# A change to a kernel

A Trainium2 kernel in raw Bass. Each change is traced through the code before it is run; then its result is given, and at the end why.

## The inputs

From the reference program:

~~~python
D_MODEL = 1024
BATCH = 1
SEQ = 512
DEPTH = 2
HEAD_DIM = 64
N_GROUPS = 4
GROUP_WIDTH = D_MODEL // N_GROUPS
D_MIX = N_GROUPS * GROUP_WIDTH
A_Q_HEADS = GROUP_WIDTH // HEAD_DIM
A_KV_HEADS = 2
D_Q_HEADS = GROUP_WIDTH // HEAD_DIM
D_KV_HEADS = 2
B_HEADS = GROUP_WIDTH // HEAD_DIM
C_HEADS = GROUP_WIDTH // HEAD_DIM
CONV_WIDTH = 3
WINDOW = 128
BLOCK = 128
GRID_W = 64
AXIS_DIM = HEAD_DIM // 2
ROPE_THETA = 10000.0
D_FF = 4 * D_MODEL
LN_EPS = 1e-5
RMS_EPS = 1e-6
DN_ALPHA = (2 * DEPTH) ** 0.25
DN_BETA = (8 * DEPTH) ** -0.25
NEG_INF = -1e30
SPLIT_SIZES = (
    A_Q_HEADS * HEAD_DIM, A_KV_HEADS * HEAD_DIM, A_KV_HEADS * HEAD_DIM,
    GROUP_WIDTH, GROUP_WIDTH, GROUP_WIDTH,
    GROUP_WIDTH,
    D_Q_HEADS * HEAD_DIM, D_KV_HEADS * HEAD_DIM, D_KV_HEADS * HEAD_DIM,
)
D_IN_PROJ = 2048
kernel_name = 'hymba_style_hybrid_encoder'
_drawn_inputs = setup_inputs
def setup_inputs(seed: int = 0) -> dict:
    key = jax.random.key(seed)
    ks = jax.random.split(key, 16)
    f32 = jnp.float32
    nrm = lambda k, shape: jax.random.normal(k, shape, dtype=f32)
    return {
        'x': nrm(ks[0], (BATCH, SEQ, D_MODEL)),
        'ln_in_g': 1.0 + 0.02 * nrm(ks[1], (D_MODEL,)),
        'ln_in_b': 0.02 * nrm(ks[2], (D_MODEL,)),
        'w_in': nrm(ks[3], (DEPTH, D_MODEL, D_IN_PROJ)) * D_MODEL ** -0.5,
        'conv_w': nrm(ks[4], (DEPTH, CONV_WIDTH, GROUP_WIDTH)) * CONV_WIDTH ** -0.5,
        'sink': 0.5 * nrm(ks[5], (DEPTH, A_Q_HEADS)),
        'qn_g': 1.0 + 0.02 * nrm(ks[6], (DEPTH, HEAD_DIM)),
        'kn_g': 1.0 + 0.02 * nrm(ks[7], (DEPTH, HEAD_DIM)),
        'grp_g': 1.0 + 0.02 * nrm(ks[8], (DEPTH, D_MIX)),
        'w_out': nrm(ks[9], (DEPTH, D_MIX, D_MODEL)) * (D_MIX ** -0.5) * DN_BETA,
        'ln1_g': 1.0 + 0.02 * nrm(ks[10], (DEPTH, D_MODEL)),
        'ln1_b': 0.02 * nrm(ks[11], (DEPTH, D_MODEL)),
        'w1': nrm(ks[12], (DEPTH, D_MODEL, D_FF)) * (D_MODEL ** -0.5) * DN_BETA,
        'w2': nrm(ks[13], (DEPTH, D_FF, D_MODEL)) * (D_FF ** -0.5) * DN_BETA,
        'ln2_g': 1.0 + 0.02 * nrm(ks[14], (DEPTH, D_MODEL)),
        'ln2_b': 0.02 * nrm(ks[15], (DEPTH, D_MODEL)),
    }
def setup_inputs(seed=0):
    import zlib
    import numpy as np
    out = dict(_drawn_inputs(seed))
    spreads = {}
    factors = {'sink': 8.0, 'qn_g': 8.0, 'kn_g': 8.0, 'grp_g': 5.751}
    for name, (base, spread) in spreads.items():
        noise = np.random.default_rng([zlib.crc32(name.encode()), seed]).standard_normal(out[name].shape)
        drawn = base * np.exp(spread * noise) if base else spread * noise
        out[name] = __import__('jax').numpy.asarray(drawn.astype(out[name].dtype))
    for name, factor in factors.items():
        out[name] = (out[name] * factor).astype(out[name].dtype)
    return out
~~~

## The kernel

This version passes the check below. Parts that the changes do not touch are left out, as marked.

~~~python
import math
from contextlib import ExitStack
import numpy as np
import concourse.bass as bass
from concourse import mybir
F32 = mybir.dt.float32
F32R = mybir.dt.float32r
ALU = mybir.AluOpType
ACT = mybir.ActivationFunctionType
AX_X = mybir.AxisListType.X
P = 128
D_MODEL = 1024
SEQ = 512
DEPTH = 2
HEAD_DIM = 64
GROUP = 256
D_FF = 4 * D_MODEL
# ... lines 18 to 21 left out
LN_EPS = 1e-5
RMS_EPS = 1e-6
ALPHA = (2 * DEPTH) ** 0.25
A_HEADS = 4
TOK = SEQ // P
KT = D_MODEL // P
BANK = 512
BLOCK = 2048
RAW = 2
RING = 4
# ... lines 32 to 35 left out
CHUNKS = D_FF // D_MODEL
CHUNK_BLOCKS = 8
MLP0 = IN_BLOCKS + OUT_BLOCKS
BLOCKS = MLP0 + CHUNKS * CHUNK_BLOCKS
MLP_G0 = 48
HALF_TOK = SEQ // 2
HALF_KT = KT // 2
# ... lines 43 to 49 left out
CHUNK_ADDS = 14
LANDED = (MLP0 // RAW + 2 * CHUNKS, MLP0 // RAW + 3 * CHUNKS)
# ... lines 52 to 54 left out
HALF = SEQ // 2 + 1
COL_CONV, COL_GRP, COL_HEADS, COL_SINK = 0, 6, 10, 14
N_COLS = 18
# ... lines 58 to 64 stand in the diff
    conv_step=8, conv_out=2, group_square=4, square_added=2, square_sum=2,
    mix_hi=12, mix_lo=10, fourier_lo=2, square_mean=10, group_rstd=10,
    qk_turned=6, k_hi=4, k_lo=4, dq_copied=2, dq_hi=4, dq_lo=2, dq_moved=32, freq=2, freq_copied=2, mixed=2, sine_copied=2, folded=2, fourier_step=4, fourier_out=2,
    scores=UNITS, biased=16, row_max=UNITS, neg_max=UNITS, sink_exp=16, probs=UNITS, denom=4,
    inv_denom=8, head_out=8, out_square=8, mix_turned=8, prob_turned=UNITS, prob_copied=UNITS, attended=UNITS,
    added=4 * 8 + CHUNKS * CHUNK_ADDS, relu=32, hidden_square=32, hidden_sum=16 * CHUNKS, hidden_hi=12 * CHUNKS, hidden_lo=12 * CHUNKS,
# ... lines 71 to 75 left out
def unit(u):
    qb, j, kv = (u % 16) // 4, (u // 2) % 2, u % 2
    if u >= 16:
        return True, j, kv, qb, 0, TOK
# ... lines 80 to 85 stand in the diff
    return (step - 3) // 2 if step >= 3 and step % 2 else None
def quad_turned_in(step):
# ... lines 88 to 103 left out
def adds_before(k):
    return kind_before(k, "w")
def last_add(k):
    return max([adds_before(i) + 1 for i in range(k) if SIDE[i][0] == "w" and SIDE[i][2:] == SIDE[k][2:]], default=0)
def build(nc, x_in, w_in, cols_in, rows_in, qk_gain_in, rope_in, dist_in, dft_in, head_dft_in, ident_first_in, out):
    ctx = ExitStack()
    with ctx:
        sems = {}
# ... lines 112 to 116 left out
        def place(name, shape, dt=F32, at=None):
            size = 4 * math.prod(shape[1:])
            offset = top[0] if at is None else at
            t = nc.alloc_sbuf_tensor_at(name, list(shape), dt, offset=offset)
            if at is None:
                top[0] += (size + 31) // 32 * 32
                assert top[0] <= nc.sbuf_usable_end, (name, top[0])
            return t, offset
        x, _ = place("x", [P, TOK, D_MODEL])
        h_hi, at_hi = place("h_hi", [P, KT, SEQ], F32R)
        h_lo, at_lo = place("h_lo", [P, KT, SEQ], F32R)
        mix_hi, _ = place("mix_hi", [P, KT, SEQ], F32R, at=at_hi)
        mix_lo, _ = place("mix_lo", [P, KT, SEQ], F32R, at=at_lo)
        w_raw, _ = place("w_raw", [P, RAW, BLOCK])
        w_hi, _ = place("w_hi", [P, RING, BLOCK], F32R)
        w_lo, _ = place("w_lo", [P, RING, BLOCK], F32R)
        hid_hi, at_hid = place("hid_hi", [P, HALF_KT, 7, HALF_TOK], F32R)
        hid_lo, _ = place("hid_lo", [P, HALF_KT, 7, HALF_TOK], F32R)
# ... lines 135 to 145 left out
        ak_twice, _ = place("ak_twice", [P, TOK, GROUP], at=rest[0])
        dq = share("dq", [P, 2, SEQ])
        dq_lo, _ = place("dq_lo", [P, 2, SEQ], F32R, at=rest[0] - 4 * 2 * SEQ)
        dk_twice, _ = place("dk_twice", [P, TOK, GROUP], at=rest[0])
# ... lines 150 to 153 left out
        bz, _ = place("bz", [P, 2, SEQ], F32, at=at_bz)
        stage = share("stage", [P, STAGES, BANK])
        rest[0] = at_bz + 4 * 2 * SEQ
        head_out, _ = place("head_out", [P, 2, GROUP], F32, at=at_bz + 4 * SEQ)
        at_bo = rest[0]
        bo = share("bo", [P, 2, SEQ])
        dq_even, _ = place("dq_even", [P, 2, SEQ], F32R, at=at_bo)
        dk_hi, _ = place("dk_hi", [P, 2, SEQ], F32R, at=at_hid + 4 * TOK * (GROUP + P))
        co, _ = place("co", [P, 2, SEQ], F32, at=at_lo + 4 * 4 * SEQ)
        ak_hi, _ = place("ak_hi", [P, 2, SEQ], F32R, at=at_hi + 4 * 6 * SEQ)
        ak_lo, _ = place("ak_lo", [P, 2, SEQ], F32R, at=at_lo + 4 * 6 * SEQ)
        sqg, _ = place("sqg", [P, 2, SEQ], F32, at=at_y)
# ... lines 166 to 169 left out
        freq, _ = place("freq", [P, 2, BANK], F32, at=at_sqd)
        head_square, _ = place("head_square", [P, GROUP], F32, at=at_sqd)
        sine, _ = place("sine", [P, 2, SEQ - HALF], F32, at=at_sqd + 4 * 2 * BANK)
        rows, at_rows = place("rows", [P, 2 * D_MODEL])
        aq, _ = place("aq", [P, 2, 2, SEQ], F32R, at=at_rows)
        hid_sum, _ = place("hid_sum", [P, 4, HALF_TOK], F32, at=at_rows)
        qk_gain, _ = place("qk_gain", [P, QK])
        cols, _ = place("cols", [P, N_COLS])
        folded = share("folded", [P, TOK, GROUP])
        dist = share("dist", [P, 3 * P])
        dft, _ = place("dft", [P, TOK // 2, SEQ], F32, at=at_third)
        rope, _ = place("rope", [P, 2, TOK, HEAD_DIM], F32, at=at_third + 4 * (TOK // 2) * SEQ)
        head_dft, _ = place("head_dft", [P, 2, P], F32, at=at_third + 4 * ((TOK // 2) * SEQ + 2 * TOK * HEAD_DIM))
        ident_first, _ = place("ident_first", [P, P + 2 * KT])
        ident, first = ident_first[:, 0:P], ident_first[:, P:P + 2 * KT]
        ones, _ = place("ones", [P, 1])
# ... lines 186 to 194 stand in the diff
        qk_r, _ = place("qk_r", [P, TOK, QK_HEADS])
        mean_sq, _ = place("mean_sq", [P, 4, TOK])
        group_r, _ = place("group_r", [P, 4, TOK])
        mx, _ = place("mx", [P, 2])
        neg_mx, _ = place("neg_mx", [P, 2])
        p_sum, _ = place("p_sum", [P, 2, 4])
        sink_e, _ = place("sink_e", [P, 2, 4])
        den, _ = place("den", [P, 2, 4])
        inv, _ = place("inv", [P, 2, 4])
        head_ss, _ = place("head_ss", [P, 2])
# ... lines 205 to 223 left out
        def wait(eng, l, name, n):
            eng.wait_ge(sems[name], at_(l, name, n))
# ... lines 226 to 282 left out
                        sp.wait_ge(sems["w_lo"], operand(l, c, i + 1))
# ... lines 284 to 307 left out
                    sp.wait_ge(sems["w_lo"], operand(l, CHUNKS - 1, T3 + 1))
                    sp.dma_start(w_raw[:, 1, :], w_in[bass.ds((l + 1) * BLOCKS + 1, 1)].rearrange("a p n -> p (a n)")).then_inc(w_landed[1], 16)
                    sp.wait_ge(sems["w_lo"], operand(l, CHUNKS - 1, B21 + 1))
# ... lines 311 to 313 left out
                    sp.wait_ge(sems["normed"], DEPTH * PER_LAYER["normed"] + 2 * t + half + 1)
# ... lines 315 to 318 left out
        def _(pe):
# ... lines 320 to 364 left out
            with pe.Fori(0, DEPTH) as l:
# ... lines 366 to 463 left out
                def side(k):
                    item = SIDE[k]
                    b = bank[6 + k % 2]
                    if k < 2:
                        wait(pe, l, "k_lo", 2 + k + 1)
                    else:
                        before = SIDE[k - 2][0]
                        if before == "s":
                            wait(pe, l, "square_mean", kind_before(k - 2, "s") + 1)
                        else:
                            wait(pe, l, "added", adds_before(k - 2) + 1)
                    if item[0] == "s":
                        g = item[1]
                        wait(pe, l, "square_added", g + 1)
                        for t in range(TOK):
                            last = pe.matmul(b[:, t:t + 1], sqg[:, 0, t * P:(t + 1) * P], ones[:], start=True, stop=True)
                        last.then_inc(sems["square_sum"], 1)
                    elif item[0] == "w":
                        _, g, t, n = item
                        if (t, n) == (0, 0):
                            block_ready(l, IN_BLOCKS + g)
                        if g == 0:
                            wait(pe, l, "mix_lo", 2)
                        elif g == 1:
                            wait(pe, l, "fourier_lo", 2)
                        else:
                            wait(pe, l, "mix_lo", 2 + 4 * (g - 2) + t + 1)
                        for j in range(2):
                            c = 2 * g + j
                            last = three(b[:], mix_hi[:, c, t * P:(t + 1) * P], mix_lo[:, c, t * P:(t + 1) * P],
                                         *w_cols(IN_BLOCKS + g, j, D_MODEL, n * BANK, BANK), j == 0, j == 1)
                        last.then_inc(sems["products"], 1)
# ... lines 496 to 559 left out
                last_sides = list(sides_of(PAIRS))
# ... lines 561 to 570 left out
                def operand_ready(c, i):
                    pe.wait_ge(sems["w_lo"], operand(l, c, i + 1))
                def hidden_tile(c, m):
                    if m % 2 == 0:
                        operand_ready(c, m // 2)
                    for kt in range(KT):
                        last = hidden(m, kt, 0, TOK, kt == 0, kt == KT - 1)
                    last.then_inc(sems["products"], 1)
# ... lines 579 to 588 left out
                def halves(c, last_chunk):
                    def added(n):
                        pe.wait_ge(sems["added"], l * PER_LAYER["added"] + c * CHUNK_ADDS + (32 + n))
                    def hidden_ready(n):
                        pe.wait_ge(sems["hidden_lo"], l * 12 * CHUNKS + c * 12 + n)
                    operand_ready(c, B11)
                    for t in range(2):
                        pe.wait_ge(sems["relu"], l * 32 + c * KT + (6 + t + 1))
# ... lines 597 to 605 left out
                    for a, b, dst, first, n in ((S2, T2, 6, False, 1), (S4, B22, 4, False, 3), (A12, B21, 2, True, None),
                                                (S3, T3, 6, False, 5), (A22, T4, 6, False, 11)):
                        operand_ready(c, b)
                        for t in range(2):
                            if n is not None:
                                added(n + t)
# ... lines 612 to 615 left out
                                half_product(a, b, dst, t, kt, first)
                def hidden_early(m):
# ... lines 618 to 637 stand in the diff
                def chunk(c, last_chunk):
                    for m in range(8):
                        if m in (2, 6, 7):
                            pe.wait_ge(sems["added"], l * PER_LAYER["added"] + c * CHUNK_ADDS + (32 - CHUNK_ADDS + {2: 10, 6: 13, 7: 14}[m]))
                        hidden_tile(c, m)
                    halves(c, last_chunk)
                with pe.Fori(1, CHUNKS - 1) as c:
                    chunk(c, False)
                chunk(CHUNKS - 1, True)
        @block.scalar
        def _(act):
            act.dma_start(ident_first[:], ident_first_in).then_inc(ident_landed, 16)
            def split_part(l, b, part, raw=None):
                c = slice(part * PART, (part + 1) * PART)
                done = act.copy(w_hi[:, b % RING, c], (w_raw[:, b % RAW, :] if raw is None else raw)[:, c])
                done.then_inc(sems["w_hi" if part == PARTS - 1 else "w_hi_part"], 1)
            def split(l, b, released=None):
                act.wait_ge(w_landed[b % RAW], l * (16 * LANDED[b % RAW]) + 16 * (b // RAW + 1))
                if released is not None:
# ... lines 657 to 668 left out
            def split_in_chunk(l, c, i):
                if i in (T1, T2, T3, T4):
                    act.wait_ge(sems["w_sum"], l * (4 * CHUNKS) + c * 4 + ((T1, T2, T3, T4).index(i) + 1))
                elif i in (B22, B21):
                    act.wait_ge(third_landed, l * (48 * CHUNKS) + c * 48 + (16 if i == B22 else 32))
# ... lines 674 to 679 left out
            def split_of_next_chunk(l, c, i):
                if i == 0:
                    act.wait_ge(third_landed, l * (48 * CHUNKS) + c * 48 + 48)
# ... lines 683 to 703 left out
                act.wait_ge(sems["centred"], 2 + half + 1)
                act.copy(rows[:, half * BANK:(half + 1) * BANK], first_row(0, half)[:]).then_inc(first_kept, 1)
            with act.Fori(0, DEPTH) as l:
# ... lines 707 to 744 left out
                def exponents(u):
# ... lines 746 to 748 left out
                    bias = neg_mx[:, u % 2:u % 2 + 1]
                    wait(act, l, "neg_max", u + 1)
                    if in_d:
                        wait(act, l, "prob_turned", u - STAGES + 1)
                        act.activation(stage[:, u % STAGES, 0:n], bank[u % 2][:, 0:n], ACT.Exp, bias=bias,
                                       scale=HEAD_DIM ** -0.5, accum_out=p_sum[:, quad, i:i + 1]).then_inc(sems["probs"], 1)
                    else:
                        head = head_of(j, kv)
                        act.activation(sink_e[:, quad, i:i + 1], cols[:, COL_SINK + head:COL_SINK + head + 1], ACT.Exp,
                                       bias=bias).then_inc(sems["sink_exp"], 1)
                        act.activation(stage[:, u % STAGES, 0:n], stage[:, u % STAGES, 0:n], ACT.Exp, bias=bias,
                                       accum_out=p_sum[:, quad, i:i + 1]).then_inc(sems["probs"], 1)
# ... lines 761 to 787 left out
                def square_head_out(q):
# ... lines 789 to 791 left out
                    act.activation(head_square[:], head_out[:, q % 2, :], ACT.Square,
                                   accum_out=head_ss[:, q % 2:q % 2 + 1]).then_inc(sems["out_square"], 1)
# ... lines 794 to 811 left out
                def stream_high_tile(t):
                    stream_high(l, 1, t, 0)
                    stream_high(l, 1, t, 1)
                for p in range(PAIRS):
# ... lines 816 to 825 left out
                    if quad_turned_in(p) is not None:
# ... lines 827 to 841 left out
                square_head_out(6)
                for u in pair(PAIRS - 1):
# ... lines 844 to 853 stand in the diff
                        if m >= 2:
                            act.wait_ge(sems["hidden_hi"], l * (12 * CHUNKS) + c * 12 + 3 * (m // 2 - 1) + 2)
                            if m % 2 == 0:
                                act.wait_ge(sems["hidden_sum"], l * (16 * CHUNKS) + c * 16 + 4 * (m // 2))
                            else:
                                act.wait_ge(sems["hidden_lo"], l * (12 * CHUNKS) + c * 12 + 3 * (m // 2 - 1) + 2)
                        act.activation(y[:, m % 2, :], bank[m][:], ACT.Relu, scale=ALPHA ** -0.5).then_inc(sems["relu"], 1)
                        act.wait_ge(sems["relu"], l * 32 + c * KT + (m + 1))
                        act.activation(y[:, m % 2, :], y[:, m % 2, :], ACT.Square).then_inc(sems["hidden_square"], 1)
                        act.wait_ge(sems["hidden_square"], l * 32 + c * KT + (m + 1))
# ... lines 864 to 867 left out
                    def sums(i):
                        act.wait_ge(sems["hidden_sum"], l * (16 * CHUNKS) + c * 16 + 4 * (i + 1))
# ... lines 870 to 886 left out
                        for i in range(2):
                            split_of_next_chunk(l, c, i)
# ... lines 889 to 922 stand in the diff
            dve.memset(half_neg[:], -0.5).then_inc(const_set, 1)
            def split(l, b):
                wait(dve, l, "w_hi", b + 1)
                dve.tensor_tensor(w_lo[:, b % RING, :], w_raw[:, b % RAW, :], w_hi[:, b % RING, :].bitcast(F32),
                                  ALU.subtract).then_inc(sems["w_lo"], 1)
            def split_gained_half(l, b, j):
# ... lines 929 to 932 left out
                c, g = slice(j * D_MODEL, (j + 1) * D_MODEL), gain_column(b, j)
                dve.scalar_tensor_tensor(out=w_lo[:, b % RING, c], in0=w_raw[:, b % RAW, c], scalar=cols[:, g:g + 1],
                                         in1=w_hi[:, b % RING, c].bitcast(F32), op0=ALU.mult, op1=ALU.subtract)\
                   .then_inc(sems["w_lo" if j else "gained_lo"], 1)
            def split_in_chunk(l, c, i):
                dve.wait_ge(sems["w_hi"], operand(l, c, i + 1))
                dve.tensor_tensor(w_lo[:, SLOT[i % CHUNK_OPERANDS], :], raw_of(i),
                                  w_hi[:, SLOT[i % CHUNK_OPERANDS], :].bitcast(F32), ALU.subtract).then_inc(sems["w_lo"], 1)
            def sum_weights(l, c, i):
# ... lines 942 to 944 left out
                if i == T1:
                    dve.wait_ge(sems["w_lo"], operand(l, c, B11 + 1))
                    dve.wait_ge(w_landed[1], l * (16 * LANDED[1]) + c * 48 + 16 * (MLP0 // RAW + 3))
                elif i == T2:
                    dve.wait_ge(sems["w_lo"], operand(l, c, T1 + 1))
                    dve.wait_ge(third_landed, l * (48 * CHUNKS) + c * 48 + 16)
                elif i == T3:
                    dve.wait_ge(sems["w_sum"], l * (4 * CHUNKS) + c * 4 + 2)
                else:
                    dve.wait_ge(sems["w_lo"], operand(l, c, T2 + 1))
                    dve.wait_ge(third_landed, l * (48 * CHUNKS) + c * 48 + 32)
                dve.tensor_tensor(dst, a, b, ALU.subtract).then_inc(sems["w_sum"], 1)
            def split_part(l, b, part):
# ... lines 958 to 964 left out
                dve.tensor_tensor(w_lo[:, b % RING, c], raw[:, c], w_hi[:, b % RING, c].bitcast(F32),
                                  ALU.subtract).then_inc(sems["w_lo" if last else "w_lo_part"], 1)
            def row_stats(t, n):
                dve.bn_stats(bn[:, t, n, :], x[:, t, n * BANK:(n + 1) * BANK]).then_inc(sems["stats"], 1)
            def variance(t, stats_done, moments_done, eps=LN_EPS / ALPHA ** 2):
                counted = dve.to_reg(stats_done)
                dve.wait_ge(x_landed[t] if t else x_half_landed[1], 16)
                dve.wait_ge(sems["stats"], counted)
# ... lines 973 to 990 stand in the diff
                                                 op0=ALU.subtract, op1=ALU.mult).then_inc(sems["centred"], 1)
            def scale(k, t):
                dve.wait_ge(sems["rstd"], 4 * k + (t + 1))
                for half in range(2):
                    dve.wait_ge(sems["centred"], 8 * k + (2 * t + half + 1))
                    c = slice(half * BANK, (half + 1) * BANK)
                    dve.scalar_tensor_tensor(out=x[:, t, c], in0=x[:, t, c], scalar=rstd[:, t:t + 1],
# ... lines 998 to 1004 stand in the diff
            def low_half(l, which, t, half):
                wait(dve, l, "h_hi", 8 * which + 2 * t + half + 1)
                src, dst = turned_half(which, t, half)
                dve.tensor_tensor(h_lo[dst], src, h_hi[dst].bitcast(F32), ALU.subtract).then_inc(sems["h_lo"], 1)
            def stream_low(l, which, t):
                low_half(l, which, t, 0)
                low_half(l, which, t, 1)
            def input_stats(t):
                dve.wait_ge(x_landed[t], 16)
                row_stats(t, 0)
                row_stats(t, 1)
                variance(t, 2 * t + 2, t + 1, LN_EPS)
            def first_norm(t):
                def row(which, half):
# ... lines 1019 to 1022 left out
                    return rows[:, half * BANK:(half + 1) * BANK]
                halves = [slice(half * BANK, (half + 1) * BANK) for half in range(2)]
                dve.wait_ge(sems["moments"], t + 1)
                for half, c in enumerate(halves):
                    dve.scalar_tensor_tensor(out=x[:, t, c], in0=x[:, t, c], scalar=moments[:, t, 0:1], in1=row(0, half),
                                             op0=ALU.subtract, op1=ALU.mult).then_inc(sems["centred"], 1)
                dve.wait_ge(sems["rstd"], t + 1)
                for half, c in enumerate(halves):
                    dve.wait_ge(sems["centred"], 2 * t + half + 1)
                    dve.scalar_tensor_tensor(out=x[:, t, c], in0=x[:, t, c], scalar=rstd[:, t:t + 1], in1=row(1, half),
                                             op0=ALU.mult, op1=ALU.add).then_inc(sems["normed"], 1)
# ... lines 1034 to 1047 left out
            with dve.Fori(0, DEPTH) as l:
# ... lines 1049 to 1131 left out
                def mix_low(g, j, src):
                    c = 2 * g + j
                    wait(dve, l, "mix_hi", c + 1)
                    dve.scalar_tensor_tensor(out=mix_lo[:, c, :], in0=src, scalar=cols[:, COL_GRP + c:COL_GRP + c + 1],
                                             in1=mix_hi[:, c, :].bitcast(F32), op0=ALU.mult, op1=ALU.subtract).then_inc(sems["mix_lo"], 1)
                def mean_square(dst, src, done):
                    dve.tensor_scalar(dst, src, ALPHA ** 2 / GROUP, ALPHA ** 2 * RMS_EPS, ALU.mult, ALU.add).then_inc(sems["square_mean"], 1)
                def scale_quad(q):
# ... lines 1140 to 1142 left out
                    if q < 4:
                        dve.tensor_tensor(den[:, b, :], p_sum[:, b, :], sink_e[:, b, :], ALU.add).then_inc(sems["denom"], 1)
# ... lines 1145 to 1151 left out
                    dve.tensor_tensor(head_out[:, b, :].rearrange("p (h d) -> p h d", h=4),
                                      bank[4 + b][:, 0:GROUP].rearrange("p (h d) -> p h d", h=4),
                                      inv[:, b, :].unsqueeze(2).to_broadcast([P, 4, HEAD_DIM]), ALU.mult).then_inc(sems["head_out"], 1)
# ... lines 1155 to 1163 left out
                def row_maximum(u):
# ... lines 1165 to 1170 left out
                    if not in_d:
# ... lines 1172 to 1175 left out
                        dve.scalar_tensor_tensor(out=stage[:, u % STAGES, 0:n], in0=dist[:, d0:d0 + n], scalar=2.0 ** (-8.0 * (head + 1) / A_HEADS),
                                                 in1=bank[u % 2][:, 0:n], op0=ALU.mult, op1=ALU.add).then_inc(sems["biased"], 1)
# ... lines 1178 to 1180 left out
                        dve.tensor_scalar(neg_mx[:, sl], mx[:, sl], cols[:, COL_SINK + head:COL_SINK + head + 1], -1.0,
                                          ALU.max, ALU.mult).then_inc(sems["neg_max"], 1)
                    else:
                        dve.reduce_max(mx[:, sl], bank[u % 2][:, 0:n], AX_X).then_inc(sems["row_max"], 1)
                        wait(dve, l, "row_max", u + 1)
                        dve.tensor_scalar(neg_mx[:, sl], mx[:, sl], -HEAD_DIM ** -0.5, None, ALU.mult).then_inc(sems["neg_max"], 1)
                row_maximum(0)
# ... lines 1188 to 1194 stand in the diff
                        g = item[1]
                        wait(dve, l, "square_sum", g + 1)
                        mean_square(mean_sq[:, g, :], b[:, 0:TOK], g)
                    elif item[0] == "w":
                        _, g, t, n = item
                        wait(dve, l, "products", 16 + adds_before(k) + 1)
                        if n == 0:
                            wait(dve, l, "group_rstd", g + 1 if g < 2 else 2 + 4 * (g - 2) + t + 1)
                        if last_add(k):
                            wait(dve, l, "added", last_add(k))
                        xs = x[:, t, n * BANK:(n + 1) * BANK]
# ... lines 1206 to 1217 stand in the diff
                       .then_inc(sems["k_lo"], 1)
                side(0)
                for ct in range(2):
# ... lines 1221 to 1223 left out
                    dve.tensor_tensor(o[:, SEQ - 1:HALF - 1:-1], cosine[:, 1:HALF - 1], sine[:, ct, :], ALU.add).then_inc(sems["fourier_step"], 1)
                    dve.tensor_copy(o[:, 0:HALF:HALF - 1], cosine[:, 0:HALF:HALF - 1]).then_inc(sems["fourier_out"], 1)
                for p in range(PAIRS):
                    for u in pair(p):
                        if u >= 2:
                            row_maximum(u)
                        if u % 2 == 0:
                            for k in sides_of(p):
                                if SIDE[k][0] == "s":
                                    side(k)
                    for k in sides_of(p):
                        if SIDE[k][0] == "w":
                            side(k)
                    if quad_turned_in(p) is not None:
                        mix_low_quad(quad_turned_in(p))
                    if quad_scaled_in(p) is not None:
# ... lines 1240 to 1242 left out
                    if p == 14:
                        normalise_first(l, 0)
                normalise_first(l, 1)
                mix_low_quad(6)
                scale_quad(7)
                stream_low(l, 1, 0)
# ... lines 1249 to 1261 stand in the diff
                    a21 = y[:, 0, HALF_TOK:SEQ]
                    def hidden_high(n):
                        dve.wait_ge(sems["hidden_hi"], l * (12 * CHUNKS) + c * 12 + n)
                    def first_quarter(i):
                        hidden_high(3 * i + 1)
                        dve.tensor_tensor(hid_lo[:, i, A11, :], quarter[A11], hid_hi[:, i, A11, :].bitcast(F32), ALU.subtract)\
                           .then_inc(sems["hidden_lo"], 1)
                    def other_quarters(i):
                        def sum_(dst, a, b, op, after):
                            if after is not None:
                                dve.wait_ge(sems["hidden_sum"], l * (16 * CHUNKS) + c * 16 + 4 * i + after)
                            dve.tensor_tensor(hid_sum[:, dst - S1, :], a, b, op).then_inc(sems["hidden_sum"], 1)
                        so_far = {k: hid_sum[:, k - S1, :] for k in (S1, S2)}
                        if i:
                            dve.wait_ge(sems["hidden_lo"], l * (12 * CHUNKS) + c * 12 + 3 * i)
                        dve.wait_ge(sems["hidden_square"], l * 32 + c * KT + 2 * i + 2)
                        sum_(S1, a21, quarter[A22], ALU.add, None)
# ... lines 1279 to 1282 left out
                        dve.tensor_tensor(hid_lo[:, i, A12:A22 + 1, :], y[:, 1, :].rearrange("p (a n) -> p a n", a=2),
                                          hid_hi[:, i, A12:A22 + 1, :].bitcast(F32), ALU.subtract).then_inc(sems["hidden_lo"], 1)
                        hidden_high(3 * i + 3)
                        dve.tensor_tensor(hid_lo[:, i, S1:S4 + 1, :], hid_sum[:], hid_hi[:, i, S1:S4 + 1, :].bitcast(F32),
                                          ALU.subtract).then_inc(sems["hidden_lo"], 1)
                    def add(n):
# ... lines 1289 to 1292 left out
                        dve.wait_ge(sems["added"], l * PER_LAYER["added"] + c * CHUNK_ADDS + (32 if before is None else 32 + before + t + 1))
                        xs = x[:, tile + t, half * BANK:(half + 1) * BANK]
                        dve.tensor_tensor(xs, bank[dst + t][:], xs, ALU.add).then_inc(sems["added"], 1)
                    def stats_of(tile, half, after):
# ... lines 1297 to 1303 stand in the diff
                    low(W2)
                    first_quarter(0)
# ... lines 1306 to 1319 left out
                    add(0)
                    low(B22)
                    add(1)
                    add(2)
                    add(3)
# ... lines 1325 to 1327 left out
                    add(4)
                    add(5)
                    low(T4)
                    add(6)
                    add(7)
                    add(8)
                    add(9)
                    if not last:
                        add(10)
                        low(CHUNK_OPERANDS + W0)
                        add(11)
                        low(CHUNK_OPERANDS + W1)
                        add(12)
# ... lines 1341 to 1352 stand in the diff
                        stream_low(l + 1, 0, 0)
                    add(12)
                    stats_of(3, 1, 11)
# ... lines 1356 to 1363 stand in the diff
                        scale(k, 2)
# ... lines 1365 to 1380 stand in the diff
                chunk(CHUNKS - 1, True)
        @block.gpsimd
        def _(pool):
# ... lines 1384 to 1386 left out
            def load_rows(k):
                pool.wait_ge(sems["normed"], 8 * k)
                pool.dma_start(rows[:], rows_in[bass.ds(k - 1, 1)].to_broadcast([P, 2 * D_MODEL])).then_inc(sems["rows"], 16)
            def power(dst, src, n):
                return pool.tensor_tensor(dst, src, half_neg[:, 0:n], ALU.pow)
            def layer_norm_rstd(k, t0=0, t1=TOK):
                for t in range(t0, t1):
                    pool.wait_ge(sems["var_ready"], 4 * k + (t + 1))
                    power(rstd[:, t:t + 1], var_eps[:, t:t + 1], 1).then_inc(sems["rstd"], 1)
            def split_low(l, b):
                wait(pool, l, "w_hi", b + 1)
                pool.tensor_tensor(w_lo[:, b % RING, :], w_raw[:, b % RAW, :], w_hi[:, b % RING, :].bitcast(F32),
                                   ALU.subtract).then_inc(sems["w_lo"], 1)
            def split_low_part(l, b, part):
# ... lines 1401 to 1406 left out
                pool.tensor_tensor(w_lo[:, b % RING, c], w_raw[:, b % RAW, c], w_hi[:, b % RING, c].bitcast(F32),
                                   ALU.subtract).then_inc(sems["w_lo" if last else "w_lo_part"], 1)
# ... lines 1409 to 1417 left out
            layer_norm_rstd(0, 2, 3)
# ... lines 1419 to 1421 left out
            layer_norm_rstd(0, 3)
            with pool.Fori(0, DEPTH) as l:
# ... lines 1424 to 1426 left out
                for g in range(2):
                    wait(pool, l, "group_square", 2 * g + 2)
                    pool.tensor_tensor(sqg[:, 0, :], sqg[:, 0, :], sqg[:, 1, :], ALU.add).then_inc(sems["square_added"], 1)
# ... lines 1430 to 1433 left out
                                .then_inc(sems["fourier_lo"], 1)
                    wait(pool, l, "square_mean", g + 1)
# ... lines 1436 to 1442 stand in the diff
                            wait(pool, l, "dq_hi", 2 * j + 2)
                            pool.tensor_tensor(dq_lo[:, j, :], dq[:, j, :], dq_even[:, j, :].bitcast(F32), ALU.subtract).then_inc(sems["dq_lo"], 1)
# ... lines 1445 to 1450 left out
                    if q == 2:
                        wait(pool, l, "w_lo", 12)
                        split_low(l, 12)
                    if q == 3:
# ... lines 1455 to 1461 stand in the diff
                layer_norm_rstd(2 * l + 2)
def lay_out(x, ln_in_g, ln_in_b, w_in, conv_w, sink, qn_g, kn_g, grp_g, w_out, ln1_g, ln1_b, w1, w2, ln2_g, ln2_b):
# ... lines 1464 to 1469 left out
    def columns(name, n, perm=None):
        return order[name] + (np.arange(n) if perm is None else perm)
# ... lines 1472 to 1504 left out
    rows = np.stack([np.concatenate([a[f"{n}_g"][l], a[f"{n}_b"][l]]) for l in range(DEPTH) for n in ("ln1", "ln2")])
# ... lines 1506 to 1544 left out
~~~

## The check

Each version is built for the chip and then run in the instruction-level simulator with its race detector on. The run must end, and the outputs must be finite and agree with the reference within bounds. A version can fail by a data race, a semaphore race, a deadlock, NaN or inf, wrong values, a read of memory that it has not written, or a refusal by the build. The simulator fills memory that was never written with NaN and refuses most reads of bytes that still belong to an earlier tile.

## Change 1, to the kernel above

~~~diff
--- before.py
+++ after.py
@@ -58,7 +58,7 @@
 PER_LAYER = dict(
     w_hi=MLP0 + CHUNKS * CHUNK_OPERANDS, w_lo=MLP0 + CHUNKS * CHUNK_OPERANDS, w_sum=4 * CHUNKS, gained_hi=3, gained_lo=3, w_hi_part=2 * (PARTS - 1), w_lo_part=2 * (PARTS - 1), products=MLP_G0 + CHUNKS * CHUNK_G,
     turned=4 * TOK, h_hi=4 * TOK, h_lo=4 * TOK,
-    stats=10, moments=5, row_sum=3, neg_mean=3, row_square=3, var_ready=8, rstd=8, centred=16, normed=16, rows=32,
+    stats=6, moments=3, row_sum=5, neg_mean=5, row_square=5, var_ready=8, rstd=8, centred=16, normed=16, rows=32,
     param=32,
     qk_gain=TOK, qk_square=TOK, dv_copied=TOK, qk_sum=TOK, qk_eps=TOK, qk_rstd=1, qk_unit=TOK,
     rope_cos=TOK, rope_sin=2 * TOK, qk_roped=2 * TOK, tk_copied=2 * TOK, aq_hi=4, aq_lo=4, bu_copied=2,
@@ -80,6 +80,7 @@
     return False, j, kv, qb, max(0, qb - 1), min(TOK, qb + 2)
 STAGES = 4
 PAIRS = UNITS // 2
+EARLY = 3
 def pair(p):
     return [u for u in (2 * p, 2 * p + 1) if 0 <= u < UNITS]
 def quad_scaled_in(step):
@@ -186,9 +187,9 @@
         half_neg, _ = place("half_neg", [P, TOK * QK_HEADS])
         bn, _ = place("bn", [P, TOK, 2, 6])
         moments, _ = place("moments", [P, TOK, 2])
-        row_sum, _ = place("row_sum", [P, 3])
-        neg_mean, _ = place("neg_mean", [P, 3])
-        row_square, _ = place("row_square", [P, 3])
+        row_sum, _ = place("row_sum", [P, 5])
+        neg_mean, _ = place("neg_mean", [P, 5])
+        row_square, _ = place("row_square", [P, 5])
         var_eps, _ = place("var_eps", [P, TOK])
         rstd, _ = place("rstd", [P, TOK])
         qk_ss, _ = place("qk_ss", [P, TOK, QK_HEADS])
@@ -618,20 +619,20 @@
                     if m % 2 == 0:
                         operand_ready(0, m // 2)
                     for kt in range(KT):
-                        if m == 3 and kt == 2:
+                        if m == EARLY - 1 and kt == KT // 2:
                             turn_stream(3)
                         hidden(m, kt, 0, 2, kt == 0, kt == KT - 1)
                 wait(pe, l, "h_lo", 8 + 4)
                 hidden_early(0)
+                hidden_early(1)
                 turn_stream(2)
-                hidden_early(1)
                 hidden_early(2)
-                hidden_early(3)
                 wait(pe, l, "h_lo", 8 + 8)
-                for m in range(4):
+                for m in range(EARLY):
                     for kt in range(KT):
                         last = hidden(m, kt, 2, 4, kt == 0, kt == KT - 1)
                     last.then_inc(sems["products"], 1)
+                hidden_tile(0, EARLY)
                 for m in range(4, 8):
                     hidden_tile(0, m)
                 halves(0, False)
@@ -844,10 +845,24 @@
                     copy_turned(u)
                 mix_high_quad(6)
                 stream_high_tile(0)
+                def row_moments(i, t, n_added):
+                    junk = y[:].rearrange("p a n -> p (a n)")
+                    if i:
+                        wait(act, l, "row_square", i)
+                    wait(act, l, "added", n_added)
+                    act.activation(junk, x[:, t, :], ACT.Copy, accum_out=row_sum[:, i:i + 1]).then_inc(sems["row_sum"], 1)
+                    wait(act, l, "row_sum", i + 1)
+                    act.activation(neg_mean[:, i:i + 1], row_sum[:, i:i + 1], ACT.Copy, scale=-1.0 / D_MODEL).then_inc(sems["neg_mean"], 1)
+                    wait(act, l, "neg_mean", i + 1)
+                    act.activation(junk, x[:, t, :], ACT.Square, bias=neg_mean[:, i:i + 1], accum_out=row_square[:, i:i + 1])\
+                       .then_inc(sems["row_square"], 1)
                 square_head_out(7)
                 mix_high_quad(7)
-                for t in range(1, TOK):
-                    stream_high_tile(t)
+                stream_high_tile(1)
+                row_moments(0, 2, 30)
+                row_moments(1, 3, 32)
+                stream_high_tile(2)
+                stream_high_tile(3)
                 def chunk(c, last):
                     def squared(m):
                         act.wait_ge(sems["products"], l * PER_LAYER["products"] + c * CHUNK_G + (MLP_G0 + m + 1))
@@ -889,34 +904,25 @@
                 with act.Fori(0, CHUNKS - 1) as c:
                     chunk(c, False)
                 chunk(CHUNKS - 1, True)
-                def row_moments(t):
-                    junk = y[:].rearrange("p a n -> p (a n)")
-                    if t == 0:
-                        wait(act, l, "hidden_lo", 12 * CHUNKS)
-                    else:
-                        wait(act, l, "row_square", t)
-                    wait(act, l, "added", 32 + CHUNK_ADDS * (CHUNKS - 1) + (8, 9, 12)[t] + 1)
-                    act.activation(junk, x[:, t, :], ACT.Copy, accum_out=row_sum[:, t:t + 1]).then_inc(sems["row_sum"], 1)
-                    wait(act, l, "row_sum", t + 1)
-                    act.activation(neg_mean[:, t:t + 1], row_sum[:, t:t + 1], ACT.Copy, scale=-1.0 / D_MODEL).then_inc(sems["neg_mean"], 1)
-                    wait(act, l, "neg_mean", t + 1)
-                    act.activation(junk, x[:, t, :], ACT.Square, bias=neg_mean[:, t:t + 1], accum_out=row_square[:, t:t + 1])\
-                       .then_inc(sems["row_square"], 1)
                 def split_parts(b, raw):
                     wait(act, l + 1, "products", NEXT_RELEASED[b] - CHUNK_G)
                     for part in range(PARTS):
                         split_part(l + 1, b, part, raw)
-                row_moments(0)
+                def second_moments(t):
+                    if t == 0:
+                        wait(act, l, "hidden_lo", 12 * CHUNKS)
+                    row_moments(2 + t, t, 32 + CHUNK_ADDS * (CHUNKS - 1) + (8, 9, 12)[t] + 1)
+                second_moments(0)
                 with act.If(l < DEPTH - 1):
                     act.wait_ge(third_landed, (l + 1) * (48 * CHUNKS))
                     split_parts(0, w_third[:])
-                row_moments(1)
+                second_moments(1)
                 with act.If(l < DEPTH - 1):
                     act.wait_ge(w_landed[1], (l + 1) * (16 * LANDED[1]) + 16)
                     split_parts(1, w_raw[:, 1, :])
                     stream_high(l + 1, 0, 0, 0)
                     stream_high(l + 1, 0, 0, 1)
-                row_moments(2)
+                second_moments(2)
         @block.vector
         def _(dve):
             dve.memset(ones[:], 1.0).then_inc(const_set, 1)
@@ -973,18 +979,18 @@
                 dve.bn_aggr(moments[:, t, :], bn[:, t, :, :].rearrange("p a b -> p (a b)")).then_inc(sems["moments"], 1)
                 dve.wait_ge(sems["moments"], moments_done)
                 dve.tensor_scalar(var_eps[:, t:t + 1], moments[:, t, 1:2], eps, None, ALU.add).then_inc(sems["var_ready"], 1)
-            def variance_of_squares(l, t):
-                wait(dve, l, "row_square", t + 1)
-                dve.tensor_scalar(var_eps[:, t:t + 1], row_square[:, t:t + 1], 1.0 / D_MODEL, LN_EPS / ALPHA ** 2, ALU.mult, ALU.add)\
+            def variance_of_squares(l, i, t):
+                wait(dve, l, "row_square", i + 1)
+                dve.tensor_scalar(var_eps[:, t:t + 1], row_square[:, i:i + 1], 1.0 / D_MODEL, LN_EPS / ALPHA ** 2, ALU.mult, ALU.add)\
                    .then_inc(sems["var_ready"], 1)
-            def centre(k, t, moments_done=None):
+            def centre(k, t, moments_done=None, i=None):
                 if moments_done is not None:
                     dve.wait_ge(sems["moments"], moments_done)
                 dve.wait_ge(sems["rows"], 16 * k)
                 for half in range(2):
                     c = slice(half * BANK, (half + 1) * BANK)
                     if moments_done is None:
-                        dve.scalar_tensor_tensor(out=x[:, t, c], in0=x[:, t, c], scalar=neg_mean[:, t:t + 1], in1=rows[:, c],
+                        dve.scalar_tensor_tensor(out=x[:, t, c], in0=x[:, t, c], scalar=neg_mean[:, i:i + 1], in1=rows[:, c],
                                                  op0=ALU.add, op1=ALU.mult).then_inc(sems["centred"], 1)
                     else:
                         dve.scalar_tensor_tensor(out=x[:, t, c], in0=x[:, t, c], scalar=moments[:, t, 0:1], in1=rows[:, c],
@@ -998,7 +1004,7 @@
                                              in1=rows[:, D_MODEL + half * BANK:D_MODEL + (half + 1) * BANK],
                                              op0=ALU.mult, op1=ALU.add).then_inc(sems["normed"], 1)
             def first_of_layer(l, t):
-                return l * 5 + (4 + t + 1)
+                return l * 3 + (4 + t + 1)
             def normalise_first(l, t):
                 centre(2 * l + 1, t, first_of_layer(l, t))
                 scale(2 * l + 1, t)
@@ -1188,7 +1194,7 @@
                 row_maximum(1)
                 mix_low(0, 0, bo[:, 0, :])
                 mix_low(0, 1, bo[:, 1, :])
-                def side(k, between=None):
+                def side(k):
                     item = SIDE[k]
                     b = bank[6 + k % 2]
                     if item[0] == "s":
@@ -1206,12 +1212,11 @@
                         dve.scalar_tensor_tensor(out=xs, in0=b[:], scalar=group_r[:, g, t:t + 1], in1=xs, op0=ALU.mult, op1=ALU.add)\
                            .then_inc(sems["added"], 1)
                         if g == 3:
-                            if between is not None:
-                                stream_low(l, 1, between)
-                            wait(dve, l, "added", adds_before(k) + 1)
-                            row_stats(t, n)
-                            if n == 1:
-                                variance(t, l * 10 + (8 + 2 * t + 2), first_of_layer(l, t))
+                            if t < 2:
+                                wait(dve, l, "added", adds_before(k) + 1)
+                                row_stats(t, n)
+                                if n == 1:
+                                    variance(t, l * 6 + (8 + 2 * t + 2), first_of_layer(l, t))
                 for kv in range(2):
                     wait(dve, l, "k_hi", 2 + kv + 1)
                     dve.tensor_tensor(dk_lo[:, kv, :], bank[6 + kv][:], dk_hi[:, kv, :].bitcast(F32), ALU.subtract)\
@@ -1249,13 +1254,19 @@
                 last_sides = list(sides_of(PAIRS))
                 side(last_sides[0])
                 mix_low_quad(7)
-                side(last_sides[1], 1)
-                normalise_first(l, 2)
+                side(last_sides[1])
+                stream_low(l, 1, 1)
                 side(last_sides[2])
                 side(last_sides[3])
+                k = 2 * l + 1
+                variance_of_squares(l, 0, 2)
+                centre(k, 2, None, 0)
+                scale(k, 2)
+                variance_of_squares(l, 1, 3)
+                centre(k, 3, None, 1)
+                scale(k, 3)
+                wait(dve, l, "w_lo", 14)
                 stream_low(l, 1, 2)
-                normalise_first(l, 3)
-                wait(dve, l, "w_lo", 14)
                 stream_low(l, 1, 3)
                 def chunk(c, last):
                     quarter = {A11: y[:, 0, 0:HALF_TOK], A12: y[:, 1, 0:HALF_TOK], A22: y[:, 1, HALF_TOK:SEQ]}
@@ -1297,7 +1308,7 @@
                         wait(dve, l, "added", 32 + CHUNK_ADDS * (CHUNKS - 1) + after + 1)
                         row_stats(tile, half)
                     def variance_of_last(t):
-                        variance(t, l * 10 + (16 + 2), l * 5 + (8 + 1))
+                        variance(t, l * 6 + (12 + 2), l * 3 + (6 + 1))
                     def low(*operands):
                         for i in operands:
                             split_in_chunk(l, c, i)
@@ -1341,12 +1352,12 @@
                         add(13)
                         return
                     k = 2 * l + 2
-                    variance_of_squares(l, 0)
-                    centre(k, 0)
+                    variance_of_squares(l, 2, 0)
+                    centre(k, 0, None, 2)
                     scale(k, 0)
                     add(10)
-                    variance_of_squares(l, 1)
-                    centre(k, 1)
+                    variance_of_squares(l, 3, 1)
+                    centre(k, 1, None, 3)
                     add(11)
                     scale(k, 1)
                     with dve.If(l < DEPTH - 1):
@@ -1356,8 +1367,8 @@
                     with dve.If(l < DEPTH - 1):
                         for part in range(PARTS):
                             split_part(l + 1, 0, part)
-                        variance_of_squares(l, 2)
-                        centre(k, 2)
+                        variance_of_squares(l, 4, 2)
+                        centre(k, 2, None, 4)
                         stream_low(l + 1, 0, 1)
                         for part in range(PARTS):
                             split_part(l + 1, 1, part)
@@ -1365,16 +1376,16 @@
                         add(13)
                         stats_of(3, 0, 13)
                         variance_of_last(3)
-                        centre(k, 3, l * 5 + (8 + 1))
+                        centre(k, 3, l * 3 + (6 + 1))
                         stream_low(l + 1, 0, 2)
                     with dve.If(l > DEPTH - 2):
                         add(13)
                         stats_of(3, 0, 13)
-                        variance_of_squares(l, 2)
+                        variance_of_squares(l, 4, 2)
                         variance_of_last(3)
-                        centre(k, 2)
+                        centre(k, 2, None, 4)
                         scale(k, 2)
-                        centre(k, 3, l * 5 + (8 + 1))
+                        centre(k, 3, l * 3 + (6 + 1))
                     scale(k, 3)
                 with dve.Fori(0, CHUNKS - 1) as c:
                     chunk(c, False)
@@ -1436,7 +1447,7 @@
                     power(group_r[:, g, :], mean_sq[:, g, :], TOK).then_inc(sems["group_rstd"], 1)
                 for q in range(8):
                     g, t = q // 4, q % 4
-                    if q >= 5:
+                    if q in (5, 6):
                         layer_norm_rstd(2 * l + 1, q - 5, q - 4)
                     if q == 0:
                         for j in range(2):
@@ -1455,7 +1466,7 @@
                         load_rows(2 * l + 1)
                     if q == 4:
                         split_low(l, 13)
-                layer_norm_rstd(2 * l + 1, TOK - 1)
+                layer_norm_rstd(2 * l + 1, 2)
                 load_params(l + 1)
                 wait(pool, l, "hidden_lo", 12 * CHUNKS)
                 load_rows(2 * l + 2)
~~~

### Trace

1. The diff in order, without judgement.
 - `PER_LAYER`: stats 10→6, moments 5→3, row_sum, neg_mean and row_square 3→5.
 - `EARLY = 3` is added.
 - `row_sum`, `neg_mean`, `row_square` grow to [P, 5].
 - PE: three early hidden tiles instead of four, `turn_stream(2)` after tile 1, `turn_stream(3)` in tile 2 at kt 4, tile 3 run whole.
 - ACT: `row_moments(i, t, n_added)` now also runs for tiles 2 and 3 of the first norm, writing `y` as junk. The end-of-layer calls use i = 2..4.
 - DVE: new indices and counts. `side` keeps bn statistics for t < 2 only. Tiles 2 and 3 are normalised after the last side, and `wait w_lo 14` moves earlier.
 - Pool: tile 2's rstd moves behind the q loop.

2. Counts of stats and moments. The input norm makes 8 stats and 4 moments. A layer then makes 4 stats (tiles 0, 1) and 2 (tile 3 at the end), 6 in all, and 2+1 = 3 moments. The waits: tile 0 stats `l*6 + 10`, tile 1 `l*6 + 12`, last `l*6 + 14`; moments `l*3 + 5`, `+6`, `+7`. For l = 1 these give 16, 18, 20 and 8, 9, 10, following layer 0's final 14 and 7. All agree.

3. Counts of the row sums. i runs 0, 1 in the first norm and 2, 3, 4 in `second_moments`. Each call increments row_sum, neg_mean and row_square once, so five a layer. `wait(act, l, "row_square", i)` orders each junk write behind the last; i = 2 waits for 2, which the first norm delivers. Columns run 0..4 of 5. Sizes go from 12 to 20 bytes, both padded to 32, so no address moves.

4. Does `row_moments(0, 2, 30)` read x before its sum is complete? `added` has 4*8 = 32 increments before the MLP. The old code called `normalise_first(l, 2)` straight after `last_sides[1]`, so tile 2 is complete with the 30th add, and tile 3 with the 32nd. ACT reads x[:, 2] after 30 and x[:, 3] after 32. The dropped DVE self-wait on `added` for t >= 2 raises a second question: `centre` rewrites x in place. It follows `variance_of_squares(l, 0, 2)`, which waits row_square 1; that increment follows ACT's last read of x[:, 2] and, through 30, the DVE add. Tile 3 has the same chain through row_square 2 and 32.

5. Is `y` free when the junk lands, earlier than the old first `squared(0)`? `sqg` shares `at_y`. Its readers are Pool (`square_added`) and PE (the `square_sum` matmuls on `sqg[:, 0]`). DVE waits `square_sum` for both groups before the adds that depend on them, and PE had waited `square_added`, so both readers are ordered before `added` 30. The previous layer's DVE reads of `y` lie behind `hidden_lo` 12*CHUNKS, which ACT itself awaited. Lines 166 to 169 may place other names nearby and are not shown. `head_square`, `freq` and `sine` sit at `at_sqd`, a separate base on the printed lines.

6. Then `squared(0)` writes `y[:, 0, :]` after the last junk Square. On ACT between them stand `stream_high_tile(2)` and `(3)`, which consume tile 3 transposed by PE, which needs tile 3 normed by DVE, which waited row_square 2. `squared(0)` itself also waits products, behind PE's `h_lo` 16. So completion is carried by semaphores rather than issue order.

7. Do ACT, DVE, PE and Pool deadlock? ACT: quad 7 high, tile 1 high, wait added 30, then 32. DVE: last[0], `mix_low_quad(7)`, last[1], `stream_low(l, 1, 1)` (needs ACT tile 1, earlier in ACT's program), last[2], last[3], then row_square. Nothing ahead of the 32nd add needs ACT beyond tile 1. PE's last sides are not among the printed lines after `hidden_early`, so they lie before it. `hidden_early(0)` waits `h_lo` 12, which is tile 1's low half, preceding last[2] in DVE as the old `between=1` did. PE's last[3] bank wait is for last[1]'s add, also earlier.

8. Pool: the old q = 7 pass would have waited tile 2's var_ready before quad 7's scaling, which the last sides need; tile 2's variance now comes after those sides. The diff restricts it to `q in (5, 6)` and runs tiles 2, 3 after the loop. rstd order stays 0, 1, 2, 3, so `4*k + t + 1` still names the right tile, and var_ready is produced in that order. That closes a cycle that a careless version would contain.

9. `wait(dve, l, "w_lo", 14)` is now before `stream_low(l, 1, 2)`. Increment 14 is Pool's `split_low(l, 13)` at q = 4, ahead of q = 7 on which DVE has already depended. It still precedes DVE's own `low(W2)`, so the w_lo increments keep one order.

10. PE banks. Early tiles use banks 0, 1, 2. The old order had tile 0 half accumulated around `turn_stream(2)`, tile 1 directly after it, and tiles 0..3 open around `turn_stream(3)`. Could a transpose share a bank with the early tiles? Old hidden_early(1..3) began with no printed wait after `turn_stream(2)`, so its banks cannot be 0..3 in a passing kernel; likewise for tile 3. The new order uses a subset. `hidden_early(1)` one step earlier still follows `h_lo` 12, so tiles 0 and 1 have left their transposed banks.

11. Accumulation: the second half starts with kt == 0 in the same bank. By the Trainium skill's PSUM page `first_mm` clears written-bits and not data, and the first half is already complete, so its columns stay. `hidden_tile(0, 3)` skips `operand_ready` for odd m, but `hidden_early(2)` awaited operand 1. Products come in order m = 0, 1, 2, 3, then 4..7, so ACT's `MLP_G0 + m + 1` holds.

12. Values: `row_square / D_MODEL + LN_EPS / ALPHA ** 2` is the same quantity as the bn variance plus eps; `centre` adds neg_mean[:, i], with i = 0, 1 in the first norm and 2, 3, 4 in the second, matched at every call. `centre(k, 3, l * 3 + (6 + 1))` keeps the moments path and passes no i, which that branch does not read. Column reuse in the next layer lies behind DVE's reads through the normed tiles.

13. No printed line yields a fault. The riskiest new access is ACT's junk write into `y` in the middle of the layer. `wait(act, l, "added", n_added)` with 30 closes it against `sqg`, and row_square closes x. The remaining doubt is an unseen alias of `y`. The forecast is a pass.

Verdict before the run: it passes the check (chance of passing: 88 in 100).

### Result

The version passed the check. It also gave the right result on a Trainium2 chip.

## Why change 1 passed

A near version deadlocked:

~~~text
DeadlockException: Deadlock detected!
simulate(): machine quiescent with 16 timeline(s) still parked — deadlock:
  Core 0: DVE waits for PL, PL waits for DVE.
  The program has branches, so an instruction said to be still to come may never run.
  Core 0: DVE is stuck at I-5852 (RegisterAlu, just before kernel.py:1212): group_rstd (Sem162) is 9 and must be >= 10. PL I-6705 (TensorTensor, kernel.py:1402) adds 1 on each pass of its loop, and PL is stuck in that loop at I-6797; 9 more instructions would add to it.
  Core 0: PL is stuck at I-6797 (TensorTensor, kernel.py:1402): var_ready (Sem133) is 6 and must be >= 7. DVE I-5687 (TensorScalarPtr, kernel.py:981) a
~~~

From that version to this one:

~~~diff
--- before.py
+++ after.py
@@ -1448,5 +1448,5 @@
                 for q in range(8):
                     g, t = q // 4, q % 4
-                    if q >= 5:
+                    if q in (5, 6):
                         layer_norm_rstd(2 * l + 1, q - 5, q - 4)
                     if q == 0:
@@ -1467,5 +1467,5 @@
                     if q == 4:
                         split_low(l, 13)
-                layer_norm_rstd(2 * l + 1, TOK - 1)
+                layer_norm_rstd(2 * l + 1, 2)
                 load_params(l + 1)
                 wait(pool, l, "hidden_lo", 12 * CHUNKS)
~~~

The change moves tile 2's variance on DVE. `variance_of_squares(l, 0, 2)` now follows `side(last_sides[3])`, while the earlier kernel normalised tile 2 before `side(last_sides[2])`. Pool's rstd for tile 2 waits for that variance through `var_ready`, so its place in Pool's program must move as well. `if q in (5, 6):` and `layer_norm_rstd(2 * l + 1, 2)` after the loop do this.

The near version kept `if q >= 5:`. At q = 7 it reached tile 2's wait, `4 * k + (t + 1)`, which is 7 for k = 1, t = 2. The message shows `var_ready` at 6: four from the input norm and two from tiles 0 and 1. DVE was parked at `group_rstd` 9, needing 10. `2 + 4 * (g - 2) + t + 1` gives 10 for g = 3, t = 3, the adds that come before tile 2's variance. Pool had not yet raised the tenth because the tile 2 wait came first. Each waited for the other.

The rule comes from the code and the message: an engine's program must not put a wait ahead of its own increment on which the awaited instruction depends. In the earlier kernel the same `q >= 5` was safe because tile 2's variance preceded tile 3's adds.

The trace in hindsight. The forecast was right. Step 8 decided it: it names the q = 7 wait on tile 2 ahead of quad 7's scaling and sees that `q in (5, 6)` removes it. The near run shows that very cycle.

Step 10 is false at "Old hidden_early(1..3) began with no printed wait": m = 2 prints `operand_ready(0, m // 2)`, a wait on `w_lo`. That wait does not order PSUM, so the conclusion stands.

Step 7 infers the PE place of the last sides, and step 10 the transposes' banks, from code that is left out. Step 5 leaves aliases of `y` open. The pass in the simulator settles these for its checks; the right result on the chip is reported separately.

To carry over. When a change moves the producer of a semaphore later on one engine, check every waiter's place in its own engine's program, and whether an increment behind that wait is needed before the producer can run.
